# A change to a kernel

A Trainium2 kernel in raw Bass. Each change is traced through the code before it is run; then its result is given, and at the end why.

## The inputs

From the reference program:

~~~python
D_MODEL = 1024
BATCH = 1
SEQ = 256
DEPTH = 1
GRID_W = 64
CTX_LEN = 256
HEAD_DIM = 64
RWKV_WIDTH = D_MODEL
RWKV_HEADS = RWKV_WIDTH // HEAD_DIM
DECAY_LORA = 64
ICLR_LORA = 64
GATE_LORA = 128
GN_EPS = 64e-5
NORM_EPS = 1e-12
CONV_WIDTH = D_MODEL
CONV_GROUPS = CONV_WIDTH // HEAD_DIM
CONV_K = 3
N_EXPERTS = 32
TOP_K = 4
D_FF = D_MODEL
SWIGLU_LIMIT = 7.0
SWIGLU_ALPHA = 1.702
MOE_BLOCK = 256
RMS_EPS = 1e-6
K_OFF = 0
V_OFF = K_OFF + RWKV_WIDTH
DECAY_OFF = V_OFF + RWKV_WIDTH
ICLR_OFF = DECAY_OFF + 2 * DECAY_LORA
STATE_COLS = ICLR_OFF + 2 * ICLR_LORA
R_OFF = STATE_COLS
GLORA_OFF = R_OFF + RWKV_WIDTH
SHIFT_COLS = GLORA_OFF + GATE_LORA
CONV_OFF = SHIFT_COLS
GATE_OFF = CONV_OFF + 3 * CONV_WIDTH
N_IN = GATE_OFF + 2 * D_MODEL
kernel_name = 'hybrid_rwkv7_shortconv_moe_diffusion_block'
~~~

The reference program's inputs, by name, type and shape:

~~~text
x: float32 [1, 256, 1024]
c: float32 [1, 1024]
ctx: float32 [1, 256, 1024]
c_ctx: float32 [1024]
w_ada: float32 [1, 1024, 6144]
b_ada: float32 [1, 6144]
norm_pre_mix: float32 [1, 1024]
norm_post_mix: float32 [1, 1024]
norm_pre_ffn: float32 [1, 1024]
norm_post_ffn: float32 [1, 1024]
w_in: float32 [1, 1024, 8576]
mu_shift: float32 [1, 3456]
w0: float32 [1, 2, 1024]
w_decay_up: float32 [1, 2, 64, 1024]
a0: float32 [1, 2, 1024]
w_iclr_up: float32 [1, 2, 64, 1024]
k_k: float32 [1, 1024]
k_a: float32 [1, 1024]
r_k: float32 [1, 16, 64]
w_gate_up: float32 [1, 128, 1024]
ln_x_w: float32 [1, 1024]
ln_x_b: float32 [1, 1024]
conv_w: float32 [1, 3, 1024]
w_out: float32 [1, 1024, 1024]
w_router: float32 [1, 1024, 32]
b_router: float32 [1, 32]
w_exp_in: float32 [1, 32, 1024, 2048]
b_exp_in: float32 [1, 32, 2048]
w_exp_out: float32 [1, 32, 1024, 1024]
b_exp_out: float32 [1, 32, 1024]
~~~

## The kernel

This version passes the check below. Parts that the changes do not touch are left out, as marked.

~~~python
from contextlib import ExitStack, contextmanager
import numpy as np
import concourse.bass as bass
from concourse import mybir
F32 = mybir.dt.float32
F32R = mybir.dt.float32r
I32 = mybir.dt.int32
ALU = mybir.AluOpType
ACT = mybir.ActivationFunctionType
AX = mybir.AxisListType.X
P = 128
D = 1024
KT = D // P
NTOK = 256
T = 2 * NTOK
TT = NTOK // P
GRID_W = 64
C = 64
NC = T // C
NL = NC // 2
NE = 32
HALF = 64
# ... lines 23 to 100 left out
def phase_semaphores(nc):
# ... lines 102 to 105 left out
    yield sem
# ... lines 107 to 111 left out
    def __call__(self, ins, sem=None):
# ... lines 113 to 116 left out
SLOTS = 12
# ... lines 118 to 120 left out
def build(nc, a):
    with ExitStack() as ctx:
# ... lines 123 to 129 left out
        PS = ctx.enter_context(nc.psum_tensor("PS", [P, 8, 512], F32))
# ... lines 131 to 145 left out
        with nc.sbuf_tensor("arena", [P, ARENA], F32) as arena:
            r = Region(arena, 0, ARENA)
            first = dict(arena=arena, zw=r.take(NSLOT, KT, P), hT=r.take(KT, T), free=r.at)
# ... lines 149 to 151 left out
def mixing_weights(nc, step, k, out, mu):
# ... lines 153 to 156 left out
    step(nc.vector.tensor_tensor(out("next"), out("q1"), out("q3"), ALU.add))
def qshift(nc, step, z, out, col, done, ctx_tokens=True):
    t0 = NTOK if ctx_tokens else 0
    add = lambda o, i, m, s=None: step(nc.vector.scalar_tensor_tensor(
        out=o, in0=i, scalar=col(m), in1=o, op0=ALU.mult, op1=ALU.add), s)
    if ctx_tokens:
        add(out[:, 1:NTOK], z[:, 0:NTOK - 1], "prev")
        yield
        add(out[:, 0:NTOK - 1], z[:, 1:NTOK], "next")
        yield
# ... lines 167 to 169 left out
    yield
    add(o[:, :, 0:GRID_W - 1], i[:, :, 1:GRID_W], "q1")
    yield
    add(out[:, t0 + GRID_W:t0 + NTOK], z[:, t0:t0 + NTOK - GRID_W], "q2")
    yield
    add(out[:, t0:t0 + NTOK - GRID_W], z[:, t0 + GRID_W:t0 + NTOK], "q3", done)
    yield
def mixing(nc, a, k, par, xl, MT, modT, npost, raw, arena, PS, zw, hT, free, cst, zw_loaded, lu_loaded, **_):
    with ExitStack() as ctx:
# ... lines 179 to 183 left out
        twT, laT, sgT = r.take(T), r.take(T), r.take(NTOK)
        k_sh, r_sh = r.take(T), r.take(NTOK)
        v_two = [r.take(T) for b in (0, 1)]
        KK, KD = r.take(T), [r.take(T) for d in (0, 1)]
        PC_two = [r.take(2 * NC) for b in (0, 1)]
        cT, tmp, scale = (r.take(KT, 2) for _ in range(3))
        bada, stat, root = r.take(48), r.take(4, 3), r.take(1)
        cu, ct = (r.take(NTOK) for _ in range(2))
        r = r.more
        RH_two = [[r.take(NL, C) for d in (0, 1)] for b in (0, 1)]
        GAT, ZB, ZX = r.take(T), r.take(T), r.take(T)
        gy_two, cv_two = ([r.take(NTOK) for b in (0, 1)] for _ in range(2))
        ys, yc, yq, bo = (r.take(NTOK) for _ in range(4))
        rows = r.take(2, 512)
        early = Region(r.tensor, r.at, r.end)
        TW, TA, CUM, E1, E2 = ([r.take(T) for d in (0, 1)] for _ in range(5))
        AL, BE, KA = ([r.take(NC, C) for d in (0, 1)] for _ in range(3))
        late = Region(r.tensor, r.at, r.end)
        AT, BT, KTK = ([r.take(NC, C) for d in (0, 1)] for _ in range(3))
        NF, NP = ([r.take(NC, C) for d in (0, 1)] for _ in range(2))
        EF2, KF2 = r.take(2 * NC, C), r.take(2 * NC, C)
        EF, KF = ([v[:, d * NC:(d + 1) * NC, :] for d in (0, 1)] for v in (EF2, KF2))
        RB, RK = ([r.take(NL, C) for d in (0, 1)] for _ in range(2))
        YY = [r.take(NC, C) for d in (0, 1)]
        SS = r.take(2, NC - 1, C)
        VT = r.take(NC, C)
        LATE = 5
        pieces = [late.take(2048) for _ in range(LATE)] + [early.take(2048) for _ in range(KT - LATE)]
# ... lines 212 to 218 left out
        chunks = lambda v: v.rearrange("p (c t) -> p c t", t=C)
        Q0P, Q0F = [chunks(v) for v in TW], [chunks(v) for v in TA]
        Q1P, Q1F = [chunks(v) for v in CUM], [chunks(v) for v in E2]
        WT, X, U2, UN2 = NF, NP, EF2, KF2
        U0, UN = EF, KF
        TP, ET = Q0P, Q0F
# ... lines 225 to 228 left out
        sig_ready, silu_ready, ss_ready, ms_ready, rms_ready, xn_ready, xt_mm, xt_ev = (sem(n) for n in (
            "sig_ready", "silu_ready", "ss_ready", "ms_ready", "rms_ready", "xn_ready", "xt_mm", "xt_ev"))
        scale_dn, ctx_dn, lat_dn = sem("scale_dn"), sem("ctx_dn"), sem("lat_dn")
        shared_mm, shared_om, shared_dn, lora_ready = (sem(n) for n in ("shared_mm", "shared_om", "shared_dn", "lora_ready"))
# ... lines 233 to 242 stand in the diff
        bank = {"c": (0, 1), "a": (3, 5), "b": (4, 6)}
        SHARED_BANK, K_BANK, V_BANK, R_BANK = (0, 1, 3), 2, 7, 1
        ADA_BANK, COLS_BANK = (6, 0, 0), (5, 0)
        SHARED_SLOT = 3
# ... lines 247 to 252 stand in the diff
        both = lambda c0, c1: slice(c0, NC + c1 + 1, NC + c1 - c0)
        state = lambda w: PS[:, STATE_BANK[w], 0:2 * C].rearrange("p (d t) -> p d t", t=C)
        block = ctx.enter_context(nc.Block())
        def tile_of(i):
            return xc[:, i, :] if i < TT else xl[:, i - TT, :]
        @block.sync
        def _(sp):
            sp.dma_start(cst[:, 0:MASKS], a["consts"][:, 0:MASKS]).then_inc(consts_in, 16)
            for i in range(4):
                src = a["ctx"] if i < TT else a["x"]
                t0 = (i % TT) * P
                sp.dma_start(tile_of(i), src[t0:t0 + P, :]).then_inc(x_in[i], 16)
# ... lines 265 to 299 left out
        def _(pool):
# ... lines 301 to 304 left out
            step = Steps(pool, S["pool_seq"])
            tt, ts = nc.gpsimd.tensor_tensor, nc.gpsimd.tensor_scalar
            for j in range(KT):
                cv, gy = cv_two[j % 2], gy_two[j % 2]
                pool.wait_ge(S["k_dn"], j + 1)
                if j:
                    pool.wait_ge(S["bon_dn"], j)
                for d in (0, 1):
                    pool.wait_ge(S["ta_ev"], 2 * j + d + 1)
                    step(ts(KD[d], TA[d], c_(j, "hka"), c_(j, "omka"), ALU.mult, ALU.add))
                    step(tt(KD[d], KD[d], k_sh, ALU.mult))
                    step(ts(TA[d], TA[d], 0.5, 0.5, ALU.mult, ALU.add), S["kd_dn"])
                pool.wait_ge(S["gat_ev"], j + 1)
                pool.wait_ge(S["zb_ev"], j + 1)
                pool.wait_ge(S["zx_ev"], j + 1)
                if j > 1:
                    pool.wait_ge(S["mt_dn"], j - 1)
                step(tt(cu, ZB[:, NTOK:T], ZX[:, 0:NTOK], ALU.mult))
                step(ts(cv, cu, c_(j, "cw1"), 0.0, ALU.mult, ALU.add))
                step(ts(ct[:, 0:NTOK - 1], cu[:, 0:NTOK - 1], c_(j, "cw0"), 0.0, ALU.mult, ALU.add))
                step(tt(cv[:, 1:NTOK], cv[:, 1:NTOK], ct[:, 0:NTOK - 1], ALU.add))
                step(ts(ct[:, 1:NTOK], cu[:, 1:NTOK], c_(j, "cw2"), 0.0, ALU.mult, ALU.add))
                step(tt(cv[:, 0:NTOK - 1], cv[:, 0:NTOK - 1], ct[:, 1:NTOK], ALU.add))
                step(tt(cv, cv, ZB[:, 0:NTOK], ALU.mult))
# ... lines 329 to 334 stand in the diff
            step = Steps(act, S["act_seq"])
            def mix(name, out, b, n, j):
                step(A(out, PS[:, b, 0:n], ACT.Copy, scale=c_(j, f"om_{name}")), S[f"om{name}_ev"])
            def square(j):
# ... lines 339 to 341 left out
                step(A(KK, k_sh, ACT.Square, scale=c_(j, "k_k")), S["sq_ev"])
            def norm(j):
                act.wait_ge(S["ssq_dn"], j + 1)
                step(A(KK, KK, ACT.Sqrt), S["nrm_ev"])
            def features(j):
                act.wait_ge(S["z_mm"], NSLOT * j + 3)
                if j:
                    act.wait_ge(S["bon_dn"], j)
                mix("r", r_sh, R_BANK, NTOK, j)
                for d in (0, 1):
                    act.wait_ge(S["lora_mm"], 4 * j + d + 1)
                    step(A(TW[d], PS[:, LORA_BANK[d], :], ACT.Tanh, scale=0.5, bias=c_(j, f"hw0_{d}")), S["tw_ev"])
                for d in (0, 1):
                    act.wait_ge(S["lora_mm"], 4 * j + d + 3)
                    step(A(TA[d], PS[:, LORA_BANK[2 + d], :], ACT.Tanh, scale=0.5, bias=c_(j, f"ha0_{d}")), S["ta_ev"])
                act.wait_ge(S["z_mm"], NSLOT * j + 2)
                if j > 1:
                    act.wait_ge(S["bonus_dn"], j - 1)
                mix("v", v_two[j % 2], V_BANK, T, j)
                for d in (0, 1):
                    act.wait_ge(S["cum_dn"], 2 * j + d + 1)
                    step(A(E1[d], CUM[d], ACT.Exp), S["e_ev"])
                    step(A(E2[d], CUM[d], ACT.Exp, scale=-1.0), S["e_ev"])
                if j:
                    act.wait_ge(S["conv_dn"], j)
                act.wait_ge(S["z_mm"], NSLOT * j + 5)
                step(A(GAT, PS[:, GATES, :], ACT.Tanh, scale=0.5), S["gat_ev"])
                act.wait_ge(S["z_mm"], NSLOT * j + 7)
                step(A(ZB, PS[:, BC, :], ACT.Copy), S["zb_ev"])
                act.wait_ge(S["gate_mm"], j + 1)
                step(A(ZX, PS[:, XG, :], ACT.Copy), S["zx_ev"])
            def evict_rows(g):
                act.wait_ge(ada_used, KT * (g + 1))
                step(A(rows[:, g % 2, :], PS[:, ADA_BANK[g], :], ACT.Copy), rows_ev)
            def shared_mix(i, o):
                n = NTOK if i == 2 else T
# ... lines 378 to 380 left out
                step(A(o, PS[:, SHARED_BANK[i], 0:n], ACT.Copy, scale=mx["om"][:, i:i + 1]), shared_om)
# ... lines 382 to 392 left out
            for kt in range(KT):
                v = hT[:, kt, 0:NTOK]
                step(A(v, v, ACT.Identity, scale=scale[:, kt, 1:2], bias=modT[:, kt, 1:2]), ctx_dn)
            shared_mix(0, twT)
            act.wait_ge(S["z_mm"], 1)
            mix("k", k_sh, K_BANK, T, 0)
# ... lines 399 to 402 left out
            step(A(twT, twT, ACT.Tanh), lora_ready)
            square(0)
            evict_rows(1)
            norm(0)
# ... lines 407 to 462 stand in the diff
                act.wait_ge(S["y_mm"], j + 1)
                step(A(ys, PS[:, EPI, 0:NTOK], ACT.Copy), S["y_ev"])
                if j == KT - 1:
                    squared(j)
                    deviation(j)
        @block.tensor
        def _(pe):
            mm = nc.tensor.matmul
            def zblock(slot, out, t0, N, signal):
                for kt in range(KT):
                    ins = mm(out, zw[:, slot, kt, :], hT[:, kt, t0:t0 + N], start=kt == 0, stop=kt == KT - 1)
                ins.then_inc(signal, 1)
            def loaded(s, j):
                pe.wait_ge(zw_loaded[s], 16 * (j + (2 if SHARED_SLOT <= s < SHARED_SLOT + 3 else 1)))
            def ahead(j, n):
                if j == KT:
                    return
                s, half, kt = n // (2 * KT), n // KT % 2, n % KT
                if n % (2 * KT) == 0:
# ... lines 482 to 490 stand in the diff
                    ins.then_inc(S["z_mm"], 1)
            def squares(j):
                pe.wait_ge(S["sq_ev"], j + 1)
                mm(PS[:, K_BANK, :], k("heads"), KK, start=True, stop=True).then_inc(S["ssq_mm"], 1)
# ... lines 495 to 501 stand in the diff
                if j:
                    pe.wait_ge(S["WT_ev"], 2 * j)
                    pe.wait_ge(S["U0_ev"], 2 * j)
                for i, src in enumerate((twT, laT)):
                    for d in (0, 1):
                        mm(PS[:, LORA_BANK[2 * i + d], :], lu[H[d], i, :], src[H[d], :], start=True, stop=True).then_inc(S["lora_mm"], 1)
            def fill(j, n):
# ... lines 509 to 516 left out
                ins = mm(PS[:, b, half * NTOK:(half + 1) * NTOK], zw[:, s, kt, :], hT[:, kt, NTOK:T], start=kt == 0, stop=kt == KT - 1)
                if kt == KT - 1:
                    ins.then_inc(S["z_mm"], 1)
                    if s == 7:
                        mm(PS[:, XG, NTOK:T], lu[:, 2, :], sgT, start=True, stop=True).then_inc(S["gate_mm"], 1)
# ... lines 522 to 542 left out
            def columns(g, b, at):
                for m in range(4):
                    ins = nc.tensor.transpose(PS[:, b, at + m * P:at + (m + 1) * P], rows[:, g % 2, m * P:(m + 1) * P], k("ident"))
                return ins
            pe.wait_ge(consts_in, 16)
            for i in range(4):
                pe.wait_ge(xn_ready, i + 1)
                for kt in range(KT):
                    if kt % 4 == 0 and i > 0:
                        pe.wait_ge(xt_ev, 2 * (i - 1) + kt // 4 + 1)
                    ins = nc.tensor.transpose(PS[:, 3 + kt // 4, (kt % 4) * P:(kt % 4 + 1) * P],
                                              xn[:, i % 2, kt * P:(kt + 1) * P], k("ident"))
# ... lines 555 to 560 left out
            shared_block(0, 0, T)
            for n in range(2 * KT):
                ahead(0, n)
            shared_block(1, 0, T)
# ... lines 565 to 577 left out
            for j in range(KT):
                def run(start, end):
                    for n in range(start, end):
                        ahead(j + 1, n)
                def waits(d, *products):
                    for n in products:
                        pe.wait_ge(S[n], 2 * j + d + 1)
                def product(out, lhsT, rhs, c, at, to, start=True, stop=True):
                    for h in (0, 1):
                        ins = mm(out[H[h ^ to], c, :], lhsT[H[h ^ at], c, :], rhs[H[h ^ at], c, :], start=start, stop=stop)
                    return ins
                def add(out, src, c, at, to):
                    for h in (0, 1):
                        ins = mm(out[H[h ^ to], c, :], k("ident")[H[h ^ at], H[h ^ at]], src[H[h ^ at], c, :], start=False, stop=True)
                    return ins
                def pair(job, b, lhsT, rhs, at):
                    for c in range(NC):
# ... lines 595 to 609 stand in the diff
                        if extra is not None:
                            more = extra(c)
                            if c == NC - 1:
                                more.then_inc(S[signal], 1)
                        product(bk(b, 1), lhsT[1], YY[1], c, at, 1 - at, stop=False)
                        ins = add(bk(b, 1), YY[1], c, at, 1 - at)
                    ins.then_inc(S[f"{job}_mm"], 1)
                def turn(job, b, src):
                    for q in range(NC // 2):
                        ins = nc.tensor.transpose(PS[:, b, q * P:(q + 1) * P], src[:, 2 * q:2 * q + 2, :], k("ident"))
                    ins.then_inc(S[f"{job}_mm"], 1)
                def mean(j):
                    pe.wait_ge(S["y_ev"], j + 1)
                    mm(PS[:, EPI, NTOK:T], k("headmean"), ys, start=True, stop=True).then_inc(S["mean_mm"], 1)
                def var_and_bonus(j):
                    pe.wait_ge(S["yq_ev"], j + 1)
                    pe.wait_ge(S["yc_dn"], j + 1)
                    pe.wait_ge(S["bon_dn"], j + 1)
# ... lines 628 to 636 stand in the diff
                    pe.wait_ge(cols_ev, 2)
                    columns(2, COLS_BANK[1], 0).then_inc(cols_mm, 1)
                    pe.wait_ge(cols_ev, 3)
# ... lines 640 to 709 stand in the diff
                    kt, i, half = n // 4, n // 2 % 2, n % 2
                    if n == 0:
                        pe.wait_ge(S["WT_ev"], 2 * KT)
                        pe.wait_ge(S["U0_ev"], 2 * KT)
                        pe.wait_ge(S["mt_dn"], KT - 1)
# ... lines 715 to 728 left out
                GAPS = 2 * NC - 2
                gap = 0
                for d in (0, 1):
                    waits(d, "WT_ev", "U0_ev")
                pe.wait_ge(S["Y64_ev"], 2 * j + 1)
                if j < KT - 1:
                    pe.wait_ge(S["ssq_dn"], j + 2)
                for i in range(NC):
                    if i > 0:
                        pe.wait_ge(S["s_dn"], (NC - 1) * j + i)
                        for d in (0, 1):
                            c = order[d][i]
                            for h in (0, 1):
                                ins = mm(state(0)[H[h], d, :], WT[d][H[h], c, :], SS[H[h], d, i - 1, :], start=True, stop=True)
                        ins.then_inc(S["u_mm"], 1)
                        between(gap, GAPS)
                        gap += 1
                    if i == NC - 1:
                        break
                    for d in (0, 1):
                        c = order[d][i]
                        for h in (0, 1):
                            out = state(1)[H[h], d, :]
                            mm(out, KTK[d][H[h], c, :], VT[H[h], c, :], start=d == 0, stop=False, skip_group_check=True)
                    if i > 0:
                        pe.wait_ge(S["un_dn"], (NC - 1) * j + i)
                    for d in (0, 1):
                        c = order[d][i]
                        for h in (0, 1):
                            un = UN if i > 0 else U0
                            ins = mm(state(1)[H[h], d, :], BT[d][H[h], c, :], un[d][H[h], c, :], start=False, stop=True, skip_group_check=True)
                    ins.then_inc(S["s_mm"], 1)
                    between(gap, GAPS)
                    gap += 1
                if j < KT - 1:
                    pe.wait_ge(S["v_dn"], j + 2)
# ... lines 765 to 777 stand in the diff
                    var_and_bonus(j)
        @block.vector
        def _(dve):
            tt, ts, stt = nc.vector.tensor_tensor, nc.vector.tensor_scalar, nc.vector.scalar_tensor_tensor
            prelude = Steps(dve, seq0)
            step = Steps(dve, S["dve_seq"])
            pp = lambda n: par[:, PAR[n], :]
            def modulation(g):
                dve.wait_ge(cols_mm, g + 1)
                src = PS[:, COLS_BANK[min(g, 1)], :].rearrange("p (m n s) -> p n m s", n=4, s=32)[:, :, :, 0:2]
                to = modT[:, g * 16:(g + 1) * 16, :].rearrange("p (n m) s -> p n m s", n=4)
                bias = bada[:, g * 16:(g + 1) * 16].rearrange("p (n m) -> p n m", n=4).unsqueeze(3).broadcast_to([P, 4, 4, 2])
                step(tt(to, src, bias, ALU.add), cols_ev)
            def shared_shift(i, o):
                n = NTOK if i == 2 else T
                dve.wait_ge(shared_om, i + 1)
                for _ in qshift(nc, step, PS[:, SHARED_BANK[i], 0:n], o, lambda m: mx[m][:, i:i + 1], shared_dn, i < 2):
                    pass
# ... lines 796 to 803 left out
            for i in range(4):
                dve.wait_ge(rms_ready, i + 1)
                step(nc.vector.reciprocal(stat[:, i, 1:2], stat[:, i, 2:3]))
# ... lines 807 to 809 left out
                for half in range(2):
                    dve.wait_ge(xt_mm, 2 * i + half + 1)
                    src = PS[:, 3 + half, :].rearrange("p (q t) -> p q t", t=P)
                    step(nc.vector.tensor_copy(hT[:, 4 * half:4 * half + 4, i * P:(i + 1) * P], src), xt_ev)
# ... lines 814 to 817 left out
            step(ts(pp("hrk"), pp("r_k"), 0.5, None, ALU.mult))
            for t in "kvr":
                mixing_weights(nc, step, k, lambda n: pp(f"{n}_{t}"), pp(f"mu_{t}"))
            modulation(0)
            step(stt(out=scale, in0=modT[:, KT:2 * KT, :], scalar=1.0, in1=pp("npm").unsqueeze(2).broadcast_to([P, KT, 2]),
                     op0=ALU.add, op1=ALU.mult), scale_dn)
            for kt in range(KT):
                v = hT[:, kt, NTOK:T]
                step(ts(v, v, scale[:, kt, 0:1], modT[:, kt, 0:1], ALU.mult, ALU.add), lat_dn)
# ... lines 827 to 831 left out
            prelude(tt(mx["next"], mx["q1"], mx["q3"], ALU.add))
            def keys(j):
                dve.wait_ge(S["omk_ev"], j + 1)
                yield from qshift(nc, step, PS[:, K_BANK, :], k_sh, lambda m: c_(j, m + "_k"), S["k_dn"])
# ... lines 836 to 844 stand in the diff
                    dve.wait_ge(S["tw_ev"], 2 * j + d + 1)
                    step(ts(TW[d], TW[d], DECAY_C, DECAY_C, ALU.mult, ALU.add))
                    yield
                    o, w, m = CUM[d], TW[d], k(f"scan{d}")
# ... lines 849 to 851 left out
                    yield
                dve.wait_ge(S["omr_ev"], j + 1)
                yield from qshift(nc, step, PS[:, R_BANK, 0:NTOK], r_sh, lambda m: c_(j, m + "_r"), S["r_dn"], False)
                for d in (0, 1):
                    dve.wait_ge(S["kd_dn"], 2 * j + d + 1)
                    step(tt(TA[d], KK, TA[d], ALU.mult))
                    yield
                    dve.wait_ge(S["e_ev"], 4 * j + 2 * d + 2)
                    e1, kk = chunks(E1[d]), chunks(KK)
                    step(tt(BE[d], chunks(TA[d]), chunks(E2[d]), ALU.mult))
                    yield
                    step(tt(KA[d], chunks(KD[d]), chunks(E2[d]), ALU.mult))
                    yield
                    ahead, behind = (slice(1, C), slice(0, C - 1)) if d == 0 else (slice(0, C - 1), slice(1, C))
                    edge, last = (0, C - 1) if d == 0 else (C - 1, 0)
                    step(tt(AL[d][:, :, ahead], kk[:, :, ahead], e1[:, :, behind], ALU.mult))
                    yield
                    step(nc.vector.tensor_copy(AL[d][:, :, edge:edge + 1], kk[:, :, edge:edge + 1]))
                    step(nc.vector.tensor_copy(PC[:, d * NC:(d + 1) * NC].unsqueeze(2), e1[:, :, last:last + 1]))
                    yield
                    step(tt(RH[d], chunks(r_sh), e1[:, NL:NC, :], ALU.mult), S["feat_dn"])
                    yield
                    if d == 0:
                        dve.wait_ge(S["omv_ev"], j + 1)
                        yield from qshift(nc, step, PS[:, V_BANK, :], v_two[j % 2], lambda m: c_(j, m + "_v"), S["v_dn"])
            def centre(j):
                dve.wait_ge(S["mean_mm"], j + 1)
                dve.wait_ge(S["y_ev"], j + 1)
                step(tt(yc, ys, PS[:, EPI, NTOK:T], ALU.subtract), S["yc_dn"])
            def spread(j):
                dve.wait_ge(S["var_mm"], j + 1)
                step(ts(yq, PS[:, EPI, 0:NTOK], GN_EPS, None, ALU.add), S["var_dn"])
                step(tt(bo, PS[:, EPI, NTOK:T], v_two[j % 2][:, NTOK:T], ALU.mult), S["bonus_dn"])
                step(ts(bo, bo, c_(j, "ln_b"), None, ALU.add))
            def merge(j):
                dve.wait_ge(S["std_ev"], j + 1)
                step(nc.vector.reciprocal(yq, yq))
                step(tt(yc, yc, yq, ALU.mult))
                step(stt(out=yc, in0=yc, scalar=c_(j, "ln_w"), in1=bo, op0=ALU.mult, op1=ALU.add))
                dve.wait_ge(S["conv_dn"], j + 1)
                step(tt(yc, yc, gy_two[j % 2], ALU.mult))
                step(tt(MT[:, j, :], yc, cv_two[j % 2], ALU.add), S["mt_dn"])
            shared_shift(0, twT)
            for _ in keys(0):
# ... lines 896 to 902 stand in the diff
            modulation(1)
# ... lines 904 to 956 stand in the diff
                        next(others, None)
                kept = ys[:, 0:2 * C].rearrange("p (d t) -> p d t", t=C)
                for i in range(NC):
                    w = both(order[0][i], order[1][i])
                    if i > 0:
                        dve.wait_ge(S["u_mm"], (NC - 1) * j + i)
                        step(tt(UN2[:, w, :], U2[:, w, :], state(0), ALU.subtract), S["un_dn"])
                        if i < NC - 1:
                            step(tt(kept, SS[:, :, i - 1, :], PC[:, w].unsqueeze(2).broadcast_to([P, 2, C]), ALU.mult))
                        between(2)
                    if i == NC - 1:
                        break
                    dve.wait_ge(S["s_mm"], (NC - 1) * j + i + 1)
                    if i == 0:
                        step(tt(SS[:, :, i, :], state(1), PC[:, w].unsqueeze(2).broadcast_to([P, 2, C]), ALU.mult), S["s_dn"])
                    else:
                        for d in (0, 1):
                            at = d * NC + order[d][i]
                            step(stt(out=SS[:, d, i, :], in0=state(1)[:, d, :], scalar=PC[:, at:at + 1], in1=kept[:, d, :],
                                     op0=ALU.mult, op1=ALU.add), S["s_dn"] if d else None)
                    between(2)
                for _ in others:
                    pass
# ... lines 980 to 984 left out
def project(nc, a, k, par, xl, MT, modT, npost, raw, raw_in, arena, PS, zw, cst, zw_loaded, table, jobs, count, bin_,
            bin_loaded, rowv, **_):
    with ExitStack() as ctx:
# ... lines 988 to 990 left out
        rows = [r.take(D) for _ in range(3)] + [rowv[:, 0, :]]
# ... lines 992 to 999 left out
        lg, ex, sel, eq, cn, pos, gg = (r.take(TT, NE) for _ in range(7))
# ... lines 1001 to 1008 left out
        names = ["in_small", "diag_dn", "rows_mm", "rows_ev", "mix_mm", "ss_ev", "ms_dn", "sd_ev", "x1_dn", "ss2_ev", "ms2_dn",
                 "sd2_ev", "h2_dn", "ht_mm", "ht_ev", "lg_mm", "negm_dn", "ex_ev", "sel_dn", "pos_mm", "g_dn", "gt_mm", "gt_ev",
                 "bias_mm", "dve_seq", "act_seq", "more_dn", "start_mm", "pos_dn", "pt_mm", "pt_ev", "inside_dn", "extra_mm"]
        S = {n: sem("c_" + n) for n in names}
        block = ctx.enter_context(nc.Block())
        @block.sync
        def _(sp):
# ... lines 1016 to 1023 left out
        def _(pe):
# ... lines 1025 to 1031 left out
            for m in range(8):
# ... lines 1033 to 1035 left out
                src = (diag if m % 2 == 0 else diag2).rearrange("p q n -> p (q n)")
                mm(PS[:, ROWS[m % 4], :], k("ones"), src, start=True, stop=True).then_inc(S["rows_mm"], 1)
            pe.wait_ge(S["rows_ev"], 8)
            for i in range(TT):
# ... lines 1040 to 1042 left out
                for kt in range(KT):
                    ins = nc.tensor.transpose(PS[:, 4 + kt // 4, (kt % 4) * P:(kt % 4 + 1) * P], h2[:, i, kt * P:(kt + 1) * P], k("ident"))
# ... lines 1045 to 1065 left out
            for i in range(TT):
                ins = nc.tensor.transpose(PS[0:NE, 7, i * P:(i + 1) * P], gg[:, i, :], k("ident"))
# ... lines 1068 to 1070 left out
            for i in range(TT):
                ins = nc.tensor.transpose(PS[0:NE, 7, (TT + i) * P:(TT + i + 1) * P], pos[:, i, :], k("ident"))
# ... lines 1073 to 1089 left out
        def _(act):
            A = nc.scalar.activation
            step = Steps(act, S["act_seq"])
# ... lines 1093 to 1098 left out
            for m in range(8):
                act.wait_ge(S["rows_mm"], m + 1)
                step(A(rows[m // 2][:, (m % 2) * 512:(m % 2 + 1) * 512], PS[:, ROWS[m % 4], :], ACT.Copy), S["rows_ev"])
# ... lines 1102 to 1121 left out
        def _(dve):
            tt, ts, stt = nc.vector.tensor_tensor, nc.vector.tensor_scalar, nc.vector.scalar_tensor_tensor
            step = Steps(dve, S["dve_seq"])
# ... lines 1125 to 1212 left out
def experts(nc, a, k, xl, MT, raw, raw_in, PS, table, jobs, count, bin_, bin_loaded, rowv, **_):
    with ExitStack() as ctx:
# ... lines 1215 to 1228 left out
        S = {n: sem("e_" + n) for n in names}
        H = [slice(HALF * h, HALF * h + HALF) for h in (0, 1)]
# ... lines 1231 to 1236 left out
        def _(sp):
            n = load(sp)
            def fetch(e, s):
                src = a["w_exp"][bass.ds(e * SLOTS + s, 1)].rearrange("o p n -> p (o n)")
                sp.dma_start(raw[:, s, :], src).then_inc(raw_in[s], 16)
# ... lines 1242 to 1259 left out
        def _(pe):
# ... lines 1261 to 1305 left out
                    ins = nc.tensor.transpose(PS[:, TR, q * P:(q + 1) * P], ac[:, q * P:(q + 1) * P], k("ident"))
# ... lines 1307 to 1324 left out
                    ins = nc.tensor.transpose(PS[:, TR, m * P:(m + 1) * P], back[:, m, :], k("ident"))
# ... lines 1326 to 1330 left out
        def _(act):
# ... lines 1332 to 1335 left out
            def hg_copy(j):
                act.wait_ge(S["ga_mm"], j + 1)
                A(hgT, PS[:, HG, :].rearrange("p (q t) -> p q t", t=HALF), ACT.Copy).then_inc(S["hg_ev"], 1)
            act.wait_ge(S["cleared"], 1)
            hg_copy(0)
            with act.Fori(0, n) as i:
                act.wait_ge(S["gate_dn"], i + 1)
                A(sg, gs, ACT.Sigmoid, scale=1.702).then_inc(S["sig_ev"], 1)
                hg_copy(i + 1)
                act.wait_ge(S["at_mm"], i + 2)
                A(aT, PS[:, TR, :].rearrange("p (q t) -> p q t", t=P), ACT.Copy).then_inc(S["at_ev"], 1)
                act.wait_ge(S["sc_mm"], i + 1)
                act.wait_ge(w_used[SLOTS - 1], i + 1)
                A(y, PS[:, Y, :], ACT.Copy).then_inc(S["y_ev"], 1)
                act.wait_ge(S["bt_mm"], i + 2)
                A(backT, PS[:, TR, 0:NTOK].rearrange("p (q t) -> p q t", t=P), ACT.Copy).then_inc(S["bt_ev"], 1)
            step = Steps(act, S["act_seq"])
# ... lines 1353 to 1359 left out
        def _(dve):
            tt, ts, stt = nc.vector.tensor_tensor, nc.vector.tensor_scalar, nc.vector.scalar_tensor_tensor
# ... lines 1362 to 1366 left out
            def bias_of():
                ts(bsel, k("halves")[0:2 * NE], cur[0:2 * NE, 0, 2 * TT:2 * TT + 1], None, ALU.mult).then_inc(S["bsel_dn"], 1)
# ... lines 1369 to 1374 left out
            with dve.Fori(0, n) as i:
# ... lines 1376 to 1393 left out
                stt(out=us, in0=us, scalar=1.0, in1=gs, op0=ALU.add, op1=ALU.mult).then_inc(S["up_dn"], 1)
# ... lines 1395 to 1400 left out
            step = Steps(dve, S["dve_seq"])
# ... lines 1402 to 1452 left out
~~~

## The check

Each version is built for the chip and then run in the instruction-level simulator with its race detector on. The run must end, and the outputs must be finite and agree with the reference within bounds. A version can fail by a data race, a semaphore race, a deadlock, NaN or inf, wrong values, a read of memory that it has not written, or a refusal by the build. The simulator fills memory that was never written with NaN and refuses most reads of bytes that still belong to an earlier tile.

## Change 1, to the kernel above

~~~diff
--- before.py
+++ after.py
@@ -233,10 +233,10 @@
         names = ["z_mm", "omk_ev", "omv_ev", "omr_ev", "k_dn", "v_dn", "r_dn", "lora_mm", "tw_ev", "ta_ev", "sq_ev", "ssq_mm",
                  "ssq_dn", "nrm_ev", "cum_dn", "e_ev", "gate_mm", "gat_ev", "zb_ev", "zx_ev", "feat_dn", "vt_mm", "vt_ev",
                  "bon_dn", "read_dn", "y_mm", "y_ev", "mean_mm", "yc_dn", "yq_ev", "var_mm", "var_dn", "std_ev", "bonus_dn",
-                 "pool_seq", "conv_dn", "kd_dn", "dve_seq", "act_seq", "y1_dn", "mt_dn", "u_mm", "un_dn", "s_mm", "s_dn"]
+                 "pool_seq", "conv_dn", "first_ev", "EF_ev", "kd_dn", "dve_seq", "act_seq", "y1_dn", "mt_dn", "u_mm", "un_dn", "s_mm", "s_dn"]
         JOBS = ["G1", "G1n", "G2", "G30", "G31", "G40", "G41", "AT", "N2P", "N2F", "BT", "KT", "Y2", "N4P", "N4F", "Y4", "N8P", "N8F",
                 "Y8", "N16P", "Y16", "TP", "X", "ET", "Y64", "WT", "U0"]
-        names += [f"{j}_{w}" for j in JOBS for w in ("mm", "ev") if (j, w) != ("G1n", "ev")]
+        names += [f"{j}_{w}" for j in JOBS for w in ("mm", "ev") if (j, w) not in (("G1n", "ev"), ("G1", "ev"), ("G2", "ev"))]
         S = {n: sem("m_" + n) for n in names}
         order = [list(range(NC)), list(range(NL - 1, -1, -1)) + list(range(NC - 1, NL - 1, -1))]
         H = [slice(C * h, C * h + C) for h in (0, 1)]
@@ -247,6 +247,8 @@
         MASKS = CONST["who"][0]
         LORA_BANK, GATES, BC, XG = (3, 5, 4, 6), 3, 5, 4
         STATE_BANK, EPI = (0, 2), 7
+        EXTRAS = 7
+        one = lambda b: PS[:, b, :].rearrange("p (c t) -> p c t", t=C)
         bk = lambda n, d: PS[:, bank[n][d], :].rearrange("p (c t) -> p c t", t=C)
         k2 = lambda n: k(n).unsqueeze(1).broadcast_to([P, NC, C])
         c_ = lambda j, n: par[:, PAR[n], j:j + 1]
@@ -329,6 +331,18 @@
                 step(ts(GAT, GAT, 0.5, 0.5, ALU.mult, ALU.add))
                 step(tt(gy, GAT[:, 0:NTOK], ZX[:, NTOK:T], ALU.mult))
                 step(tt(cv, cv, GAT[:, NTOK:T], ALU.mult), S["conv_dn"])
+                pool.wait_ge(S["first_ev"], 5 * (j + 1))
+                step(tt(YY[0], NF[0], k2("eye"), ALU.add), S["y1_dn"])
+                step(tt(YY[1], YY[1], k2("eye"), ALU.add), S["y1_dn"])
+                pool.wait_ge(S["r_dn"], j + 1)
+                if j:
+                    pool.wait_ge(S["mt_dn"], j)
+                step(tt(bo, KD[0][:, NTOK:T], KD[1][:, NTOK:T], ALU.add))
+                step(ts(bo, bo, c_(j, "hrk"), 0.0, ALU.mult, ALU.add))
+                step(tt(bo, bo, r_sh, ALU.mult), S["bon_dn"])
+                pool.wait_ge(S["G40_ev"], j + 1)
+                pool.wait_ge(S["G41_ev"], j + 1)
+                step(tt(RK[0], RK[0], RK[1], ALU.add), S["read_dn"])
         @block.scalar
         def _(act):
             A = nc.scalar.activation
@@ -407,56 +421,61 @@
             features(0)
             evict_rows(2)
             for j in range(KT):
-                def halves(job, out, d, b, other=False):
+                def halves(job, out, d, b):
                     act.wait_ge(S[f"{job}_mm"], (1 if job == "vt" else 2) * j + d + 1)
                     src = PS[:, b, :].rearrange("p (q n) -> p q n", n=P)
                     to = out.rearrange("p (q e) c -> p q e c", e=2)
                     for h in (0, 1):
                         for e in (0, 1):
-                            ins = A(to[H[1 - h if other else h], :, e, :], src[H[e], :, H[h]], ACT.Copy)
+                            ins = A(to[H[h], :, e, :], src[H[e], :, H[h]], ACT.Copy)
                             if (h, e) != (1, 1):
                                 step(ins)
                     step(ins, S[f"{job}_ev"])
-                def copy(job, out, b, scale=(1.0, 1.0)):
+                def copy(job, out, b, scale=1.0, only=(0, 1)):
                     act.wait_ge(S[f"{job}_mm"], j + 1)
-                    for d in (0, 1):
-                        step(A(out[d], bk(b, d), ACT.Copy, scale=scale[d]), S[f"{job}_ev"])
+                    for d in only:
+                        A(out[d], bk(b, d), ACT.Copy, scale=scale).then_inc(S[f"{job}_ev"], 1)
                 def squared(j):
                     act.wait_ge(S["yc_dn"], j + 1)
                     step(A(yq, yc, ACT.Square), S["yq_ev"])
                 def deviation(j):
                     act.wait_ge(S["var_dn"], j + 1)
                     step(A(yq, yq, ACT.Sqrt), S["std_ev"])
-                halves("vt", VT, 0, bank["a"][0])
+                halves("vt", VT, 0, bank["b"][0])
                 if j:
                     squared(j - 1)
-                for job, out, b in (("AT", AT, "a"), ("BT", BT, "c")):
-                    for d in (0, 1):
-                        halves(job, out[d], d, bank[b][d], other=job == "AT" and d == 1)
+                copy("N2P", Q0P, "b")
+                copy("N2F", Q0F, "a")
+                copy("AT", AT, "c")
                 if j:
                     deviation(j - 1)
-                copy("N2P", Q0P, "b")
-                copy("N2F", Q0F, "c")
-                copy("N4P", Q1P, "c")
-                copy("N4F", Q1F, "b")
+                copy("N4P", Q1P, "b")
+                copy("N4F", Q1F, "a")
                 if j < KT - 1:
                     act.wait_ge(S["z_mm"], NSLOT * (j + 1) + 1)
                     act.wait_ge(S["kd_dn"], 2 * j + 2)
                     mix("k", k_sh, K_BANK, T, j + 1)
+                copy("Y2", YY, "c", only=(1,))
                 copy("N8P", Q0P, "b")
-                copy("N8F", Q0F, "c")
+                copy("N8F", Q0F, "a")
                 if j < KT - 1:
                     square(j + 1)
-                copy("N16P", Q1P, "c")
+                copy("Y4", YY, "c", only=(1,))
+                copy("N16P", Q1P, "b")
+                copy("Y8", YY, "c", only=(1,))
+                copy("X", X, "a")
+                copy("Y16", YY, "c", only=(1,))
                 if j < KT - 1:
                     norm(j + 1)
-                copy("TP", TP, "b")
-                copy("X", X, "a")
-                copy("ET", ET, "b", (1.0, -1.0))
+                halves("BT", BT[0], 0, bank["a"][0])
+                copy("TP", TP, "c", only=(0,))
+                halves("BT", BT[1], 1, bank["a"][1])
+                copy("ET", ET, "b", only=(0,))
                 for d in (0, 1):
                     halves("KT", KTK[d], d, bank["c"][d])
+                copy("Y64", YY, "a", only=(1,))
                 copy("WT", WT, "a")
-                copy("U0", U0, "b", (-1.0, -1.0))
+                copy("U0", U0, "b", -1.0)
                 if j < KT - 1:
                     features(j + 1)
                 step(A(root, k("ones")[:, 0:1], ACT.Sqrt))
@@ -482,9 +501,8 @@
                     loaded(s, j)
                     if s == 0 and j > 1:
                         pe.wait_ge(S["s_dn"], (NC - 1) * (j - 1))
-                    if s == 1 and j > 1:
-                        pe.wait_ge(S["var_dn"], j - 1)
-                        pe.wait_ge(S["bonus_dn"], j - 1)
+                    if s == 1 and j > 0:
+                        pe.wait_ge(S["G40_ev"], j)
                 cols = slice(half * NTOK, (half + 1) * NTOK)
                 ins = mm(PS[:, (K_BANK, V_BANK)[s], cols], zw[:, s, kt, :], hT[:, kt, cols], start=kt == 0, stop=kt == KT - 1)
                 if (kt, half) == (KT - 1, 1):
@@ -495,7 +513,7 @@
             def receptance(j):
                 loaded(2, j)
                 if j:
-                    pe.wait_ge(S["Y64_ev"], 2 * j)
+                    pe.wait_ge(S["KT_ev"], 2 * j)
                 zblock(2, PS[:, R_BANK, 0:NTOK], NTOK, NTOK, S["z_mm"])
             def loras(j):
                 pe.wait_ge(lu_loaded, 16 * (j + 1))
@@ -595,15 +613,20 @@
                         product(bk(b, 0), lhsT[0], rhs[0], c, 0, 0)
                         ins = product(bk(b, 1), lhsT[1], rhs[1], c, at, 1 - at)
                     ins.then_inc(S[f"{job}_mm"], 1)
-                def triangle(c, d, b):
-                    return product(bk(b, d), KA[d], AL[d], c, 0, 0)
-                def readout(c, d, b):
-                    out = bk(b, d)
+                def triangle(c, d, out):
+                    return product(out, KA[d], AL[d], c, 0, 0)
+                def readout(c, d, out):
                     if c < NL:
                         return product(out, BE[d][:, NL:NC, :], RH[d], c, 0, 0)
                     for h in (0, 1):
                         ins = mm(out[H[h], c, :], KA[d][H[h], c, :], RH[d][H[h], c - NL, :], start=True, stop=True)
                     return ins
+                def flip(job, b, src):
+                    for c in range(NC):
+                        for d in (0, 1):
+                            for h in (0, 1):
+                                ins = mm(bk(b, d)[H[h ^ d], c, :], src[d][H[h], c, :], k("ident")[H[h], H[h]], start=True, stop=True)
+                    ins.then_inc(S[f"{job}_mm"], 1)
                 def series(job, b, lhsT, at, extra=None, signal=None):
                     for c in range(NC):
                         ins = product(bk(b, 0), lhsT[0], YY[0], c, 0, 0)
@@ -628,9 +651,6 @@
                     mm(PS[:, EPI, 0:NTOK], k("headmean"), yq, start=True, stop=True)
                     mm(PS[:, EPI, NTOK:T], k("heads"), bo, start=True, stop=True).then_inc(S["var_mm"], 1)
                 RH = RH_two[j % 2]
-                pe.wait_ge(S["v_dn"], j + 1)
-                pe.wait_ge(S["gat_ev"], j + 1)
-                turn("vt", bank["a"][0], chunks(v_two[j % 2]))
                 if j == 0:
                     pe.wait_ge(rows_ev, 3)
                     columns(1, COLS_BANK[1], 0).then_inc(cols_mm, 1)
@@ -640,70 +660,71 @@
                 pe.wait_ge(S["r_dn"], j + 1)
                 waits(1, "feat_dn")
                 pair("G1", "c", BE, AL, 0)
-                pe.wait_ge(S["vt_ev"], j + 1)
+                pe.wait_ge(S["gat_ev"], j + 1)
                 pe.wait_ge(S["zb_ev"], j + 1)
                 pair("G2", "a", AL, BE, 0)
                 pe.wait_ge(S["zx_ev"], j + 1)
                 for c in range(NC):
                     ins = product(bk("b", 1), BE[1], AL[1], c, 0, 0)
                 ins.then_inc(S["G1n_mm"], 1)
-                run(0, 8)
+                pe.wait_ge(S["v_dn"], j + 1)
+                turn("vt", bank["b"][0], chunks(v_two[j % 2]))
                 if j:
                     mean(j - 1)
-                waits(1, "G2_ev", "G1_ev")
-                for d in (0, 1):
-                    turn("AT", bank["a"][d], AL[d])
-                for d in (0, 1):
-                    turn("BT", bank["c"][d], BE[d])
-                run(8, 16)
+                run(0, 8)
+                pe.wait_ge(S["first_ev"], 5 * (j + 1))
+                pe.wait_ge(S["vt_ev"], j + 1)
+                pair("N2P", "b", NF, NP, 1)
+                pair("N2F", "a", NP, NF, 1)
+                waits(1, "EF_ev")
+                flip("AT", "c", AL)
                 if j:
                     var_and_bonus(j - 1)
-                pe.wait_ge(S["y1_dn"], j + 1)
-                pair("N2P", "b", NF, NP, 1)
-                waits(1, "BT_ev")
-                pair("N2F", "c", NP, NF, 1)
-                waits(1, "N2P_ev", "AT_ev")
-                series("Y2", "a", Q0P, 0, lambda c: triangle(c, 1, "b"), "G31_mm")
-                waits(1, "N2F_ev")
-                pair("N4P", "c", Q0F, Q0P, 0)
+                run(8, 16)
+                waits(1, "N2P_ev", "N2F_ev")
+                pair("N4P", "b", Q0F, Q0P, 0)
+                pair("N4F", "a", Q0P, Q0F, 0)
+                pe.wait_ge(S["y1_dn"], 2 * (j + 1))
+                waits(1, "AT_ev")
+                if j:
+                    pe.wait_ge(S["bonus_dn"], j)
+                series("Y2", "c", Q0P, 0, lambda c: triangle(c, 0, one(EXTRAS)), "G30_mm")
+                waits(1, "N4P_ev", "N4F_ev")
+                pair("N8P", "b", Q1F, Q1P, 1)
+                pair("N8F", "a", Q1P, Q1F, 1)
+                waits(1, "Y2_ev")
+                pe.wait_ge(S["G30_ev"], j + 1)
+                series("Y4", "c", Q1P, 1, lambda c: triangle(c, 1, one(EXTRAS)), "G31_mm")
+                waits(1, "N8P_ev", "N8F_ev")
+                pair("N16P", "b", Q0F, Q0P, 0)
+                waits(1, "Y4_ev")
                 pe.wait_ge(S["G31_ev"], j + 1)
-                pair("N4F", "b", Q0P, Q0F, 0)
-                waits(1, "N4P_ev", "Y2_ev")
-                series("Y4", "a", Q1P, 1, lambda c: readout(c, 0, "c"), "G40_mm")
-                waits(1, "N4F_ev")
-                pair("N8P", "b", Q1F, Q1P, 1)
-                pe.wait_ge(S["G40_ev"], j + 1)
-                pair("N8F", "c", Q1P, Q1F, 1)
-                waits(1, "N8P_ev", "Y4_ev")
-                series("Y8", "a", Q0P, 0, lambda c: readout(c, 1, "b"), "G41_mm")
-                waits(1, "N8F_ev")
-                pair("N16P", "c", Q0F, Q0P, 0)
-                waits(1, "N16P_ev", "Y8_ev")
-                series("Y16", "a", Q1P, 1, lambda c: triangle(c, 0, "b"), "G30_mm")
-                run(16, 20)
+                series("Y8", "c", Q0P, 0, lambda c: readout(c, 0, one(EXTRAS)), "G40_mm")
                 if j < KT - 1:
                     squares(j + 1)
+                pair("X", "a", KF, [VT, VT], 0)
+                waits(1, "N16P_ev", "Y8_ev")
+                series("Y16", "c", Q1P, 1, lambda c: readout(c, 1, bk("b", 0)), "G41_mm")
+                waits(1, "X_ev")
                 for d in (0, 1):
-                    turn("KT", bank["c"][d], KA[d])
+                    turn("BT", bank["a"][d], BE[d])
+                run(16, 20)
                 waits(1, "Y16_ev")
-                pe.wait_ge(S["G30_ev"], j + 1)
+                flip("TP", "c", YY)
+                run(20, 23)
+                waits(1, "TP_ev")
                 pe.wait_ge(S["G41_ev"], j + 1)
-                for c in range(NC):
-                    for d in (0, 1):
-                        for h in (0, 1):
-                            ins = mm(bk("b", d)[H[h ^ d], c, :], YY[d][H[h], c, :], k("ident")[H[h], H[h]], start=True, stop=True)
-                ins.then_inc(S["TP_mm"], 1)
-                pair("X", "a", KF, [VT, VT], 0)
-                waits(1, "TP_ev")
                 for c in range(NC):
                     product(bk("b", 0), EF[0], TP[0], c, 0, 0)
                     ins = product(bk("b", 1), EF[1], TP[1], c, 1, 0)
                 ins.then_inc(S["ET_mm"], 1)
-                run(20, 26)
-                waits(1, "ET_ev", "KT_ev")
-                series("Y64", "c", ET, 0)
-                run(26, 32)
-                waits(1, "Y64_ev", "X_ev")
+                for d in (0, 1):
+                    turn("KT", bank["c"][d], KA[d])
+                run(23, 27)
+                waits(1, "ET_ev", "BT_ev")
+                series("Y64", "a", ET, 0)
+                run(27, 32)
+                waits(1, "Y64_ev")
                 pair("WT", "a", AT, YY, 1)
                 pair("U0", "b", YY, X, 1)
                 def out_rows(n):
@@ -765,13 +786,15 @@
                 pe.wait_ge(S["read_dn"], j + 1)
                 pe.wait_ge(S["un_dn"], (NC - 1) * (j + 1))
                 for c in range(NL):
+                    out = PS[:, EPI, c * C:(c + 1) * C]
+                    for d in (0, 1):
+                        i = order[d].index(NL + c)
+                        for h in (0, 1):
+                            mm(out[H[h]], SS[H[h], d, i - 1, :], RH[d][H[h], c, :], start=d == 0, stop=False)
+                        for h in (0, 1):
+                            mm(out[H[h]], UN[d][H[h], NL + c, :], RB[d][H[h], c, :], start=False, stop=False)
                     for h in (0, 1):
-                        out = PS[H[h], EPI, c * C:(c + 1) * C]
-                        for d in (0, 1):
-                            i = order[d].index(NL + c)
-                            mm(out, SS[H[h], d, i - 1, :], RH[d][H[h], c, :], start=d == 0, stop=False)
-                            mm(out, UN[d][H[h], NL + c, :], RB[d][H[h], c, :], start=False, stop=False)
-                        ins = mm(out, VT[H[h], NL + c, :], RK[0][H[h], c, :], start=False, stop=True)
+                        ins = mm(out[H[h]], VT[H[h], NL + c, :], RK[0][H[h], c, :], start=False, stop=True)
                 ins.then_inc(S["y_mm"], 1)
                 if j == KT - 1:
                     mean(j)
@@ -836,9 +859,13 @@
             def norms(j):
                 dve.wait_ge(S["ssq_mm"], j + 1)
                 step(ts(KK, PS[:, K_BANK, :], 1e-24, None, ALU.max), S["ssq_dn"])
+                yield
                 dve.wait_ge(S["nrm_ev"], j + 1)
-                step(nc.vector.reciprocal(KK, KK))
+                for part in (slice(0, NTOK), slice(NTOK, T)):
+                    step(nc.vector.reciprocal(KK[:, part], KK[:, part]))
+                    yield
                 step(stt(out=KK, in0=k_sh, scalar=c_(j, "k_k"), in1=KK, op0=ALU.mult, op1=ALU.mult))
+                yield
             def features(j):
                 RH, PC = RH_two[j % 2], PC_two[j % 2]
                 for d in (0, 1):
@@ -896,7 +923,8 @@
                 pass
             shared_shift(1, laT)
             shared_shift(2, sgT)
-            norms(0)
+            for _ in norms(0):
+                pass
             dve.wait_ge(masks_in, 16)
             for _ in features(0):
                 pass
@@ -904,53 +932,60 @@
             modulation(2)
             for j in range(KT):
                 PC = PC_two[j % 2]
+                def mask(out, src, m, signal):
+                    step(tt(out, src, k2(m), ALU.mult), S[signal])
                 dve.wait_ge(S["G1_mm"], j + 1)
                 for d in (0, 1):
-                    step(tt(NF[d], bk("c", d), k2(f"nF{d}"), ALU.mult))
-                    step(tt(EF[d], bk("c", d), k2(f"eF{d}"), ALU.mult), S["G1_ev"])
+                    mask(NF[d], bk("c", d), f"nF{d}", "first_ev")
                 dve.wait_ge(S["G2_mm"], j + 1)
                 for d in (0, 1):
-                    step(tt(NP[d], bk("a", d), k2(f"nP{d}"), ALU.mult), S["G2_ev"])
+                    mask(NP[d], bk("a", d), f"nP{d}", "first_ev")
                 dve.wait_ge(S["G1n_mm"], j + 1)
-                step(tt(YY[1], bk("b", 1), k2("nF1"), ALU.mult))
-                step(tt(YY[1], YY[1], k2("eye"), ALU.add))
-                step(tt(YY[0], NF[0], k2("eye"), ALU.add), S["y1_dn"])
+                mask(YY[1], bk("b", 1), "nF1", "first_ev")
                 if j:
                     centre(j - 1)
+                for d in (0, 1):
+                    mask(EF[d], bk("c", d), f"eF{d}", "EF_ev")
+                if j:
                     spread(j - 1)
+                keyed = keys(j + 1) if j < KT - 1 else iter(())
+                normed = norms(j + 1) if j < KT - 1 else iter(())
                 def summed(job, b):
                     dve.wait_ge(S[f"{job}_mm"], j + 1)
-                    step(tt(YY[0], YY[0], bk(b, 0), ALU.add), S[f"{job}_ev"])
-                    step(nc.vector.tensor_copy(YY[1], bk(b, 1)), S[f"{job}_ev"])
-                def triangle(d, b):
+                    tt(YY[0], YY[0], bk(b, 0), ALU.add).then_inc(S[f"{job}_ev"], 1)
+                def triangle(d):
                     dve.wait_ge(S[f"G3{d}_mm"], j + 1)
-                    step(tt(KF[d], bk(b, d), k2(f"sF{d}"), ALU.mult), S[f"G3{d}_ev"])
+                    mask(KF[d], one(EXTRAS), f"sF{d}", f"G3{d}_ev")
                 def readout(d, b):
                     dve.wait_ge(S[f"G4{d}_mm"], j + 1)
                     kl = k(f"iF{d}").unsqueeze(1).broadcast_to([P, NL, C])
-                    step(tt(RB[d], bk(b, d)[:, 0:NL, :], kl, ALU.mult))
-                    step(tt(RK[d], bk(b, d)[:, NL:NC, :], kl, ALU.mult), S[f"G4{d}_ev"])
-                summed("Y2", "a")
-                triangle(1, "b")
+                    step(tt(RB[d], b[:, 0:NL, :], kl, ALU.mult))
+                    step(tt(RK[d], b[:, NL:NC, :], kl, ALU.mult), S[f"G4{d}_ev"])
                 if j:
                     merge(j - 1)
-                summed("Y4", "a")
-                readout(0, "c")
-                if j < KT - 1:
-                    for _ in keys(j + 1):
-                        pass
-                summed("Y8", "a")
-                readout(1, "b")
-                step(tt(RK[0], RK[0], RK[1], ALU.add), S["read_dn"])
-                summed("Y16", "a")
-                triangle(0, "b")
-                if j < KT - 1:
-                    norms(j + 1)
-                step(tt(bo, KD[0][:, NTOK:T], KD[1][:, NTOK:T], ALU.add))
-                step(stt(out=bo, in0=bo, scalar=c_(j, "hrk"), in1=r_sh, op0=ALU.mult, op1=ALU.mult), S["bon_dn"])
+                summed("Y2", "c")
+                triangle(0)
+                for _ in range(3):
+                    next(keyed, None)
+                summed("Y4", "c")
+                triangle(1)
+                for _ in keyed:
+                    pass
+                summed("Y8", "c")
+                readout(0, one(EXTRAS))
+                next(normed, None)
+                summed("Y16", "c")
+                readout(1, bk("b", 0))
+                dve.wait_ge(S["TP_mm"], j + 1)
+                nc.vector.tensor_copy(TP[1], bk("c", 1)).then_inc(S["TP_ev"], 1)
+                next(normed, None)
+                dve.wait_ge(S["ET_mm"], j + 1)
+                ts(ET[1], bk("b", 1), -1.0, None, ALU.mult).then_inc(S["ET_ev"], 1)
+                next(normed, None)
                 dve.wait_ge(S["Y64_mm"], j + 1)
-                step(tt(YY[0], YY[0], bk("c", 0), ALU.subtract), S["Y64_ev"])
-                step(nc.vector.tensor_copy(YY[1], bk("c", 1)), S["Y64_ev"])
+                tt(YY[0], YY[0], bk("a", 0), ALU.subtract).then_inc(S["Y64_ev"], 1)
+                for _ in normed:
+                    pass
                 others = features(j + 1) if j < KT - 1 else iter(())
                 def between(n):
                     for _ in range(n):
~~~

### Trace

1. Hunks in order.
- Names: adds `first_ev`, `EF_ev`; drops `G1_ev`, `G2_ev`.
- Banks: `EXTRAS = 7`, `one(b)`. Bank 7 is also `EPI` and `V_BANK`.
- Pool: gains both YY seeds, `bo`, and the RK sum; increments `y1_dn` twice, then `bon_dn`, `read_dn`.
- Scalar: `copy` loses `step` and gains `only`; new order; vt is read from bank 4; AT becomes a plain copy.
- Tensor `ahead`: slot 1 now waits `G40_ev >= j`. `receptance` waits `KT_ev` instead of `Y64_ev`.
- Tensor body: `flip`, new banks for vt, N*, Y*, G3*, G4*, BT, TP, Y64; runs re-split.
- y loop: both halves interleaved.
- Vector: `norms` becomes a generator; masks split; summed, TP[1] and ET[1] without `step`; `keys` and `norms` spread out.

2. Names. Printed waits on `G1_ev` and `G2_ev` were `waits(1, "G2_ev", "G1_ev")`, now removed. Two semaphores come and two go, so the count is unchanged. Uses in omitted lines cannot be seen.

3. Opening banks, c=(0,1), a=(3,5), b=(4,6). G1 writes 0,1. G2 writes 3,5 after `gat_ev` (reader of bank 3) and `zb_ev` (bank 5). G1n writes 6 after `zx_ev`. vt writes bank 4: XG was bank 4, and `zx_ev` was waited above. At j=0 `columns(1, ...)` to bank 0 no longer follows the vt waits; it follows `rows_ev` 3, which ACT raises in `evict_rows(2)` after `features(0)`, so the bank's earlier row data has been copied. N2P writes 4,6: `vt_ev` frees 4; `first_ev` 5(j+1) includes the YY[1] mask, which frees 6. N2F writes 3,5, freed by the same five masks. The AT flip writes 0,1 after `EF_ev` 2j+2, behind both EF masks and the NF masks. No bank is left open here.

4. Seeds. Is YY complete before Y2? Pool waits `first_ev` 5(j+1), writes YY[0] from NF[0] and adds eye to YY[1]; tensor waits `y1_dn` 2(j+1). At j=0 that is 5 and 2, at j=7 40 and 16. All five increments are from Vector and both `y1_dn` from Pool. Operands are SBUF only, which Pool needs because GpSimd cannot access PSUM, per the Trainium skill's PSUM page. The eye mask is in place because `first_ev` follows Vector's `masks_in` wait.

5. bo on Pool. It is written after `mt_dn >= j`, so merge(j-1) has finished with it; `r_dn` j+1 covers `r_sh`; KD is Pool's own. The next overwrite of `r_sh` waits `bon_dn` (j+1 in `features(j+1)`). `var_and_bonus(j-1)` needs only `bon_dn` j, set in the previous Pool trip. Could `mt_dn` j block tensor? y1 precedes that wait, and merge(j-1) needs std from ACT after AT, which needs neither bo(j) nor Y2. That chain runs one way.

6. Middle trip j=3, opening order. Vector: five masks, centre(2) (mean_mm 3), EF, spread(2) (var_mm 3), merge(2), Y2. Tensor: G1, G2, G1n, vt, mean(2), run, N2P, N2F, flip, var(2). ACT: vt, squared(2), N2P, N2F, AT, deviation(2). Tensor's mean comes before its `first_ev` wait; the flip needs EF, which follows centre but precedes spread. Each wait points to something earlier in the other queues.

7. Bank 7. mean(j-1) follows `v_dn` j+1. Y2's extra G30 follows `bonus_dn` j, and spread reads bank 7 for `var_dn` before that. G31 waits `G30_ev` j+1, G40 waits `G31_ev` j+1. The next V block begins at n=16 through `ahead(j+1, 16)`, so its wait is `G40_ev >= j+1`; run(16,20) stands after Y16. `G40_ev` is on the second readout step, behind the RB read. At j=0 it is 1, and j'=1 satisfies `j > 0`. At the end of j, y writes bank 7 after `v_dn` j+2. Dropping the `var_dn` and `bonus_dn` waits is covered by Y2's `bonus_dn` wait.

8. Y chain. Y4, Y8, Y16 each write 0,1 after the previous `_ev` reaches 2j+2, one increment from Vector (YY[0]) and one from ACT (YY[1]). Neither engine can add the next trip's increment before tensor issues that trip's product, so 2j+2 means both. One wait is lower: `pe.wait_ge(S["Y64_ev"], 2 * j + 1)` in the scan, which either engine's increment could meet. Tensor has already passed `waits(1, "Y64_ev")` at 2j+2 before WT, so both increments are ordered ahead of it. Vector reads bank 0 while ACT reads bank 1; at Y64 it is 3 and 5, at ET 6 and 4: no shared bank.

9. Missing `step`. Vector's program order alone does not make a read-after-write safe, by the Trainium skill's VectorE page. YY[0] written at Y2 is read by Vector at Y4 only after `Y4_mm`, and tensor issued Y4 after `Y2_ev` 2j+2. For Y2 itself the writer is Pool through `y1_dn`. ACT's Q0P and Q1P rewrites pass through tensor in the same manner: N8P overwrites N2P's data after products that read it.

10. Back half. N4 and N8 write a,b after the preceding pair's events; N16P goes to b after `N8P_ev`. X writes a after `N8F_ev` and reads KF after `G30_ev`, `G31_ev`. Y16's readout(1) uses bank 4 after `N16P_ev`. BT goes to a after `X_ev`; TP to c after `Y16_ev`; ET to b after `TP_ev` and `G41_ev`; KT to c after `TP_ev`; Y64 to a after `BT_ev`, `ET_ev`; WT to a after `Y64_ev`; U0 to b with ET already read. Signs: ET[1] still gets -1, U0 -1 in both. R in bank 1 follows `KT_ev` 2j, c's last use before the scan.

11. Cycle through keys and norms? ACT's square(j+1) sits before its Y4 copy and wants k_sh. Vector finishes keys after triangle(1), needing G31 from Y4's product, which needs only `Y2_ev`, `G30_ev` and N4P. ACT's Y2, N8P and N8F copies precede square. squares(j+1) follows Y8; Vector's first `next(normed)` follows readout(0), and ACT's norm follows its Y16 copy; the second `next(normed)` wants norm, which does not depend on TP. No cycle. Square's own waits, lines 339-341, are omitted.

12. AT by flip: `[H[h ^ d], c]` swaps the halves for d=1, as `other=True` did. In the y loop, halves 0 and 1 are different quadrants, so one half's start leaves the other's bits alone; series already keeps two such groups open through its product and add. `order[1].index(4..7)` is 7..4, so `i - 1` is within SS's 7 entries.

13. features(j+1) on Vector rewrites AL, BE, KA after `Y64_mm`; tensor's flips, turns, triangles and readouts of them are earlier in its queue, and MATMULs complete in program order per the Trainium skill's TensorE page. RK: `read_dn` precedes y, and the last trip gives 8.

14. Runs 0-8, 8-16, 16-20, 20-23, 23-27, 27-32 cover all 32. The riskiest new access is bank 7 shared by EPI, extras and V, closed by `pe.wait_ge(S["bonus_dn"], j)` and `pe.wait_ge(S["G40_ev"], j)`. No fault was found; the remaining doubt is the two-engine increments and the omitted lines. The forecast is a pass.

Verdict before the run: it passes the check (chance of passing: 82 in 100).

### Result

The version passed the check. It also gave the right result on a Trainium2 chip.

## Why change 1 passed

A near version failed with a semaphore race:

~~~text
SemaphoreRace: Activation (I-873) waits for semaphore $227 m_Y2_ev >= 1, which can be met by DVE (I-11646) (incremented it to 1) and also by Activation (I-871) (incremented it to 2): on hardware the wait may pass after either.
~~~

From that version to this one:

~~~diff
--- before.py
+++ after.py
@@ -435,5 +435,5 @@
                     act.wait_ge(S[f"{job}_mm"], j + 1)
                     for d in only:
-                        step(A(out[d], bk(b, d), ACT.Copy, scale=scale), S[f"{job}_ev"])
+                        A(out[d], bk(b, d), ACT.Copy, scale=scale).then_inc(S[f"{job}_ev"], 1)
                 def squared(j):
                     act.wait_ge(S["yc_dn"], j + 1)
@@ -953,5 +953,5 @@
                 def summed(job, b):
                     dve.wait_ge(S[f"{job}_mm"], j + 1)
-                    step(tt(YY[0], YY[0], bk(b, 0), ALU.add), S[f"{job}_ev"])
+                    tt(YY[0], YY[0], bk(b, 0), ALU.add).then_inc(S[f"{job}_ev"], 1)
                 def triangle(d):
                     dve.wait_ge(S[f"G3{d}_mm"], j + 1)
@@ -978,11 +978,11 @@
                 readout(1, bk("b", 0))
                 dve.wait_ge(S["TP_mm"], j + 1)
-                step(nc.vector.tensor_copy(TP[1], bk("c", 1)), S["TP_ev"])
+                nc.vector.tensor_copy(TP[1], bk("c", 1)).then_inc(S["TP_ev"], 1)
                 next(normed, None)
                 dve.wait_ge(S["ET_mm"], j + 1)
-                step(ts(ET[1], bk("b", 1), -1.0, None, ALU.mult), S["ET_ev"])
+                ts(ET[1], bk("b", 1), -1.0, None, ALU.mult).then_inc(S["ET_ev"], 1)
                 next(normed, None)
                 dve.wait_ge(S["Y64_mm"], j + 1)
-                step(tt(YY[0], YY[0], bk("a", 0), ALU.subtract), S["Y64_ev"])
+                tt(YY[0], YY[0], bk("a", 0), ALU.subtract).then_inc(S["Y64_ev"], 1)
                 for _ in normed:
                     pass
~~~

The place most easily broken is a semaphore raised once by each of two engines: `Y2_ev`, `Y4_ev`, `Y8_ev`, `Y16_ev`, `TP_ev`, `ET_ev` and `Y64_ev`.

In the near version, `copy` and `summed` went through `step(...)`. The message shows Activation I-873 waiting for `m_Y2_ev >= 1`, which DVE I-11646 or Activation I-871 could meet. That wait is likely the one `Steps` places to order Activation behind its own earlier instruction; its body is left out. DVE's increment can satisfy it while Activation's own copy is unfinished.

The passing version uses bare `.then_inc(S[f"{job}_ev"], 1)` on both sides, so these increments no longer go through `step`. The consumer, `waits(1, "Y2_ev")`, asks for 2j+2, which needs both engines. The scan's lower `Y64_ev` wait, 2j+1, follows `waits(1, "Y64_ev")` on the same queue.

Dropping the self-wait leaves the data ordered. `summed("Y4", "c")` rereads `YY[0]` only after `Y4_mm`, and tensor issues Y4 after `Y2_ev` reaches 2j+2.

The VectorE page supplies the other half: a same-engine read-after-write still needs ordering. The TP, ET and Y64 lines were changed alike; no message names them.

The trace in hindsight. Steps 8 and 9 decided it: step 8 checked the two-engine counts at tensor's waits, and step 9 showed that data stays ordered without `step`. Neither said why `step` had to go: its own wait on the shared semaphore could be met by the other engine.

Step 11 is false in "needs only `Y2_ev`, `G30_ev` and N4P". Tensor also waits for `N4F_ev`, and issues N8P and N8F, before Y4. ACT's N4F copy precedes `square(j + 1)`, so no cycle follows.

Step 11 names square's left-out waits. Steps 8 and 9 also lean on the unprinted body of `Steps`. The pass settles step 14's doubt about two-engine increments for the checker; the separate chip run gave the right result.

To carry over. When a job's evictions are split between two engines that raise one semaphore, check every wait on it, including any self-wait a step helper adds: each must need both increments or follow a wait that did, unless the increment it does not count is ordered after that wait or after the increments it counts. Then check that data stays ordered where the helper was removed.
